# A change to a kernel

A Trainium2 kernel in raw Bass. Each change is traced through the code before it is run; then its result is given, and at the end why.

## The inputs

From the reference program:

~~~python
D_MODEL = 1024
BATCH = 1
SEQ = 512
DEPTH = 2
D_RNN = 1024
RNN_BLOCKS = 16
RNN_BLOCK = D_RNN // RNN_BLOCKS
CONV_WIDTH = 4
LRU_C = 8.0
N_HEADS = 16
QK_NOPE = 64
QK_ROPE = 32
V_HEAD = 64
Q_LORA = 384
KV_LORA = 256
ROPE_THETA = 10000.0
Q_BLOCK = 128
D_MIX = N_HEADS * V_HEAD
IN_WIDTH = 2 * D_RNN + Q_LORA + KV_LORA + QK_ROPE + 2 * D_MIX
D_FF = 3 * D_MODEL
FFN_CONV_WIDTH = 3
ALPHA = (2 * DEPTH) ** 0.25
BETA = (8 * DEPTH) ** -0.25
EPS = 1e-6
NEG_INF = -1e30
HY_WIDTH = D_MODEL // 4
HY_GROUPS = 4
ATT_WIDTH = D_MODEL // 2
ATT_HEADS = 4
ATT_HEAD_DIM = ATT_WIDTH // (2 * ATT_HEADS)
POOL_WINDOWS = (2, 4, 8, 16)
POOL_WIDTH = D_MODEL - HY_WIDTH - ATT_WIDTH
POOL_GROUP = POOL_WIDTH // len(POOL_WINDOWS)
IN_WIDTH_2 = 3 * HY_WIDTH + 3 * ATT_WIDTH + POOL_WIDTH
ROPE_THETA_2 = 500000.0
ROPE_DIM = ATT_HEAD_DIM // 4
HY_EMB = 33
HY_BANDS = (HY_EMB - 1) // 2
HY_FILTER_HIDDEN = 64
HY_DECAY_TARGET = 1e-2
HY_FAST_DECAY = 0.3
HY_SLOW_DECAY = 1.5
HY_SHIFT = 0.0
def setup_inputs(seed=0):
    out = dict(first_inputs(seed))
    for name, value in second_inputs(seed + 1).items():
        if name != "x":
            out[name + "_2"] = value
    return out
def setup_inputs(seed=0):
    import zlib
    import numpy as np
    out = dict(_drawn_inputs(seed))
    spreads = {}
    factors = {'gx_b': 8.0,
     'ga_b': 27.099,
     'q_norm_g': 8.0,
     'kv_norm_g': 8.0,
     'ffn_conv_b': 3.672,
     'hy_conv_b_2': 3.948,
     'hy_fb1_2': 6.194,
     'hy_freq1_2': 5.392,
     'hy_fb2_2': 4.656,
     'hy_freq2_2': 5.101,
     'att_lq1_2': 7.924,
     'att_lk1_2': 5.522,
     'att_lk2_2': 11.13,
     'att_subln_g_2': 3.466,
     'pool_b_2': 7.706,
     'pool_scale_2': 4.454,
     'moe_bgc_2': 7.952,
     'moe_bgf_2': 25.298,
     'ple_bg_2': 26.165,
     'att_lq2_2': 4.401}
    for name, (base, spread) in spreads.items():
        noise = np.random.default_rng([zlib.crc32(name.encode()), seed]).standard_normal(out[name].shape)
        drawn = base * np.exp(spread * noise) if base else spread * noise
        out[name] = jnp.asarray(drawn.astype(out[name].dtype))
    for name, factor in factors.items():
        out[name] = (out[name] * factor).astype(out[name].dtype)
    return out
~~~

## The kernel

This version passes the check below. Parts that the changes do not touch are left out, as marked.

~~~python
from contextlib import ExitStack
import numpy as np
import concourse.bass as bass
from concourse import mybir
F32 = mybir.dt.float32
F32R = mybir.dt.float32r
I32 = mybir.dt.int32
ALU = mybir.AluOpType
ACT = mybir.ActivationFunctionType
AXX = mybir.AxisListType.X
ds = bass.ds
P = 128
S = 512
D = 1024
DEPTH = 2
HEAD = 1
C8 = D // P
ALPHA = float((2 * DEPTH) ** 0.25)
HEADS = 16
NOPE, ROPE, VH = 64, 32, 64
QC, KVC = 3, 2
FF = 3 * D
FC = FF // P
SCALE1 = float((NOPE + ROPE) ** -0.5)
EPS1 = 1e-6
PAIRS = HEADS // 2
# ... lines 27 to 59 left out
    at, out = 0, {}
# ... lines 61 to 70 left out
        self.sem, self.n, self.off = sem, 0, 0
# ... lines 72 to 76 left out
    def step(self, eng, ins):
        self.inc(ins)
        eng.wait_ge(self.sem, self.now())
# ... lines 80 to 92 left out
    def at(self, name, kb, shape, dt=F32):
        size = int(np.prod(shape[1:])) * 4
        off = self.base + int(kb * 1024)
        assert off + size <= self.end, (name, off + size - self.end)
        return self.nc.alloc_sbuf_tensor_at(name, shape, dt, offset=off)
class Shared:
    def __init__(self, nc, mem, ps):
        self.ps = ps
# ... lines 101 to 112 left out
def load_unit(sp, sem, ring, d_w, slot, unit):
    sp.dma_start(ring[:, slot, :], d_w[ds(unit, 1)].rearrange("a p n -> p (a n)")).then_inc(sem[f"w_in{slot}"], 16)
def split_unit(g, nc, sem, sh, slot, split_slot, n, apart=None):
# ... lines 116 to 135 left out
def split_units(g, nc, sem, sh, start, stop):
    def split(n, arrived, slot, split_slot):
        if arrived is not None:
            g.wait_ge(sem[f"w_in{slot}"], arrived)
# ... lines 140 to 156 left out
def split_apart(g, nc, sem, sh, n, apart):
    if n >= RAW:
        g.wait_ge(sem[f"w_in{n % RAW}"], n // RAW * 16)
# ... lines 160 to 164 left out
def unit_products(pe, nc, sem, sh, xh, xl, bank, n, parity, first=True, last=True, ready=None, order=range(8), apart=None):
# ... lines 166 to 168 left out
        if ready is not None and k in ready:
            pe.wait_ge(sem[ready[k][0]], ready[k][1])
        mm = three(nc, bank, wh[:, k, :], wl[:, k, :], xh[:, k, :], xl[:, k, :],
                   first and k == order[0], last and k == order[-1])
    mm.then_inc(sem["unit_done"], 1)
def two_units(pe, nc, sem, sh, xh, xl, banks, n, parity, ready, order=tuple(range(C8)), at_first=1):
# ... lines 175 to 184 left out
    def at(name, value):
        return value + layer * per_layer[name]
    return at
def shifted_norm(nc, sem, sh, r, z0, x0, t0, ident, ones_c, ones_d, eps, eps_copy, gain, shift, sqb, sqa, za, tk, of_x):
    ps, z, xh, xl = sh.ps, sh.z, sh.xh, sh.xl
# ... lines 190 to 277 left out
    class Scalar:
        def residual(self, act, m):
            if m:
                act.wait_ge(sem["t_taken"], t0 + m)
            nc.scalar.activation(ps_res, xh[:, m, :], ACT.Copy, scale=ALPHA).then_inc(sem["t_ready"], 1)
# ... lines 283 to 291 left out
        def root(self, act):
            act.wait_ge(sem["var_ready"], r + 1)
            nc.scalar.activation(std, var, ACT.Sqrt, bias=eps).then_inc(sem["std_there"], 1)
        def normalise(self, act):
            for k in range(C8):
                act.wait_ge(sem["zn_ready"], r * C8 + k + 1)
                nc.scalar.activation(xh[:, k, :], z[:, k, :], ACT.Identity, scale=gain(k), bias=shift(k))
                nc.scalar.activation(z[:, k, :], z[:, k, :], ACT.Identity, scale=gain(k), bias=shift(k)).then_inc(sem["xa_ready"], 1)
# ... lines 300 to 313 left out
def entry_sums(nc, sem, sh, r, x0, ident, ones_d, bias, shift_b, eps, sqb, sqa, tk):
    ps, z = sh.ps, sh.z
    ps_bias, ps_sums, ps_sq, ps_sq7, ps_delta = ps[:, 7, 256:256 + C8], ps[:, 1, 0:4 * C8], ps[:, 3, 0:4], ps[:, 2, 0:4], ps[:, 4, :]
    delta, square, var, std, rstd, part = (tk[:, n, :] for n in range(6))
    class Tensor:
        def mean_bias(self, pe):
            nc.tensor.matmul(ps_bias, ones_d, bias, start=True, stop=True).then_inc(sem["bias_mm"], 1)
# ... lines 321 to 336 left out
    class Vector:
        def shift(self, dve, do):
# ... lines 339 to 341 left out
            do(V.tensor_scalar(shift_b, bias, part[:, 0:1], None, ALU.subtract))
# ... lines 343 to 354 left out
    class Scalar:
        def rows(self, act, gain, zn):
# ... lines 357 to 361 left out
            for k in range(C8 + 1):
                if k < C8:
                    act.wait_ge(sem["zn_ready"], zn + k + 1)
                    nc.scalar.activation(z[:, k, :], z[:, k, :], ACT.Identity, scale=gain(k), bias=shift_b[:, k:k + 1]
# ... lines 366 to 369 left out
            nc.scalar.activation(std, var, ACT.Sqrt, bias=eps).then_inc(sem["std_there"], 1)
# ... lines 371 to 380 left out
def entry_norm(nc, sem, sh, ident, par, g0, b0, tk):
    ps, z, xh, xl = sh.ps, sh.z, sh.xh, sh.xl
# ... lines 383 to 388 left out
        V = nc.vector
# ... lines 390 to 396 left out
    def scalar(act):
        for k in range(C8):
            act.wait_ge(sem["in_rows"], k + 1)
            g, b = par[:, g0 + k:g0 + k + 1], par[:, b0 + k:b0 + k + 1]
            nc.scalar.activation(xh[:, k, :], z[:, k, :], ACT.Identity, scale=g, bias=b)
            nc.scalar.activation(z[:, k, :], z[:, k, :], ACT.Identity, scale=g, bias=b).then_inc(sem["xa_ready"], 1)
# ... lines 403 to 410 left out
STREAM_SEMS = [f"w_in{j}" for j in range(RAW)] + ["w_turn", "w_hi", "w_split", "unit_done"]
# ... lines 412 to 418 left out
def first_block(nc, mem, sh, d_x, d_pos, d_cst, d_w, d_gw, d_par, d_par2):
    with ExitStack() as ctx:
        ps, xh, xl = sh.ps, sh.xh, sh.xl
        at = mem.at
# ... lines 423 to 427 left out
        gate_r = at("gate_r", 80, [P, C8, S])
        merged_h = at("merged_h", 80, [P, C8, S], F32R)
        rnn_in = at("rnn_in", 96, [P, C8, S])
        vals = at("vals", 112, [P, 4, D])
# ... lines 432 to 438 stand in the diff
        m2b = at("m2b", 188, [P, PAIRS - EARLY, S])
        tx = at("tx", 88, [P, 2, S])
        ta = at("ta", 92, [P, 2, S])
# ... lines 442 to 454 left out
        lru = at("lru", 203.9375, [P, 6, C8])
# ... lines 456 to 464 left out
        names = (STREAM_SEMS + SHIFT_SEMS + ["z_ready", "x_ready", "xa_ready", "sqrt_there",
                 "gw_in", "par_in", "cst_in", "pos_in", "first_in0", "first_in1", "first_in2", "first_in3", "first_hi0", "first_hi1",
                 "first_xh", "first_xl", "consts", "x_in0", "x_in1", "x_in2", "x_in3",
                 "lat_evac", "x_tap", "conv_ready", "lat_sq", "lat_mm", "lat_std", "lat_rstd", "lat_ready",
                 "kpe_ready", "dve_step", "ang_ready", "sin_ready", "abs_ready", "expl_ready", "lru_ready", "half_ready",
                 "gate_mm", "gate_sig", "a_ready", "th_ready", "w1_ready", "m2_ready", "mu_ready", "g_ready", "rnn_done",
# ... lines 471 to 473 left out
        sem, sem_range = sems(nc, ctx, names)
# ... lines 475 to 478 left out
        def col(layer, name, k=0):
            return one(pars[layer], k + PAR1[name][0])
        SCORE_BANK, SCORE_AT = (0, 0, 1, 2), (0, P, 0, 0)
# ... lines 482 to 485 left out
        def gate_unit(p, which):
            base = U_ATT + PER_PAIR * p
            return base + which + (1 if p < PAIRS - 1 else 0)
# ... lines 489 to 494 left out
        def v_bank(t):
            return (t + 2) % 4
        def g_bank(m):
# ... lines 498 to 503 stand in the diff
                              ones_d[:, :], eps[:, 3:4], eps[:, 2:3],
                              lambda k, layer=layer, n=n: col(layer, f"ln{n + 1}_g", k), lambda k, layer=layer, n=n: col(layer, f"ln{n + 1}_b", k),
                              sqb, sqa[:, :], za[:, :], tk, n == 1) for layer in range(DEPTH) for n in range(2)]
# ... lines 507 to 510 left out
        with nc.Block() as block:
            @block.sync
            def _(sp):
# ... lines 514 to 531 left out
                for layer in range(DEPTH):
                    at = counts(layer, PER1)
                    gates_from = U_X // 2
                    if layer:
                        stream_units(sp, sem, sh.ring, d_w, 0, layer * U1, layer * U1 + gates_from)
# ... lines 537 to 543 stand in the diff
                        sp.wait_ge(sem["shift_mm"], 2 * DEPTH)
                        sp.dma_start(par2[:, :], d_par2[0:1].rearrange("a p n -> p (a n)")).then_inc(sem["par_in"], 16)
                    stream_units(sp, sem, sh.ring, d_w, 0, layer * U1 + U_DOWN + 3 * DOWN_PER, layer * U1 + U1)
                sp.wait_ge(sem["par_in"], 16 * DEPTH + 16)
                for j in range(SPLIT, RAW):
                    sp.wait_ge(sem[f"w_in{j}"], DEPTH * U1 // RAW * 16)
            @block.gpsimd
            def _(g):
                nc.gpsimd.memset(ones_d[:, :], 1.0 / D).then_inc(sem["consts"], 1)
# ... lines 553 to 565 left out
                for layer in range(DEPTH):
                    for n, (first, per_chunk) in enumerate(((U_OUT, 1), (U_DOWN, DOWN_PER))):
# ... lines 568 to 583 left out
            def _(pe):
                pe.sem_inc(sem["unit_done"], SPLIT)
                for layer in range(DEPTH):
# ... lines 587 to 603 left out
                        for k in range(QC):
                            mm = nc.tensor.matmul(ps[:, 5, :], ones_d[:, :], lat_sq[:, KVC + k, :], start=(k == 0), stop=(k == QC - 1))
                        mm.then_inc(sem["lat_mm"], 1)
                    def rnn_gates(p):
# ... lines 608 to 616 stand in the diff
                        for t in range(4):
                            tok = slice(t * P, t * P + P)
                            if c:
                                pe.wait_ge(sem["v_ready"], at("v_ready", t + 1))
                            else:
                                pe.wait_ge(sem["conv_ready"], at("conv_ready", t + 5))
# ... lines 623 to 627 left out
                    for m in range(C8):
                        if m < 4:
                            pe.wait_ge(sem["lat_evac"], at("lat_evac", m + 3))
                        else:
                            pe.wait_ge(sem["conv_ready"], at("conv_ready", m - 3))
# ... lines 633 to 664 left out
                    def scores(h):
# ... lines 666 to 668 left out
                        for i, b in enumerate(ORDER):
# ... lines 670 to 686 left out
                                    mm = nc.tensor.transpose(ps[:, bank, to:to + P], pb[:, h % 2, PB_AT[b] + j * P:PB_AT[b] + j * P + P], ident)
                            mm.then_inc(sem["t_mm"], 1)
                    def weigh(p):
                        pe.wait_ge(sem["pt_ready"], at("pt_ready", 6 * p + 6))
# ... lines 691 to 697 stand in the diff
                    def project_early(p):
                        n = qk_unit(p + 1)
                        pe.wait_ge(sem["w_split"], at("w_split", n + 1))
# ... lines 701 to 713 left out
                    pe.wait_ge(sem["gate_sig"], at("gate_sig", 2 * PAIRS))
# ... lines 715 to 724 left out
                    for p in range(PAIRS):
                        h, more = 2 * p, p < PAIRS - 1
# ... lines 727 to 758 left out
                    pe.wait_ge(sem["merged"], at("merged", PAIRS - 1))
                    for m in range(C8):
                        if m >= 4:
                            pe.wait_ge(sem["z_ready"], at("z_ready", m - 3))
                        unit(ps[:, m % 4, :], U_OUT + m, m % 2, merged_h, merged_l,
                             ready={C8 - 1: ("merged", at("merged", PAIRS))} if m == 0 else None)
# ... lines 765 to 796 left out
            def _(act):
# ... lines 798 to 806 left out
                for layer in range(DEPTH):
                    at = counts(layer, PER1)
                    act.wait_ge(sem["abs_ready"], at("abs_ready", 1))
                    nc.scalar.activation(lru[:, 1, :], lru[:, 0, :], ACT.Exp, scale=-1.0).then_inc(sem["expl_ready"], 1)
# ... lines 811 to 817 left out
                    def rnn_gates(p):
                        i = p % 2
                        act.wait_ge(sem["gate_mm"], at("gate_mm", 2 * p + 1))
                        if p >= 2:
                            act.wait_ge(sem["w1_ready"], at("w1_ready", p - 1))
# ... lines 823 to 838 stand in the diff
                        nc.scalar.activation(rnn_in[:, m, :], ps[:, x_bank(m), :], ACT.Identity, scale=col(layer, "conv_w", 3 * C8 + m),
                                             bias=col(layer, "conv_b", m)).then_inc(sem["x_tap"], 1)
                        if m == 0:
                            for n, (bank, width) in enumerate(((4, KVC * P), (5, QC * P))):
                                act.wait_ge(sem["lat_mm"], at("lat_mm", n + 1))
                                nc.scalar.activation(stat[:, n, :], ps[:, bank, :], ACT.Sqrt, scale=float(D) / width,
                                                     bias=eps[:, 3:4]).then_inc(sem["lat_std"], 1)
# ... lines 846 to 850 left out
                    for c in range(KVC):
                        for t in range(4):
# ... lines 853 to 856 left out
                            nc.scalar.activation(vals[:, t, c * S:c * S + S], ps[:, v_bank(t), :], ACT.Copy
                                                 ).then_inc(sem["v_ready"], 1)
                        rnn_gates(C8 - 2 + c)
                    for p in range(PAIRS):
                        act.wait_ge(sem["m2_ready"], at("m2_ready", p + 1))
                        nc.scalar.activation(m2(p), m2(p), ACT.Sqrt).then_inc(sem["mu_ready"], 1)
                    act.wait_ge(sem["w1_ready"], at("w1_ready", PAIRS))
# ... lines 864 to 866 left out
                    def evac_q(h, bank):
# ... lines 868 to 871 left out
                        nc.scalar.activation(qt[0:64, h % 2, :], ps[0:64, bank, :], ACT.Copy, scale=SCALE1).then_inc(sem["qn_ready"], 1)
# ... lines 873 to 876 left out
                    def expo(h):
                        for i, b in enumerate(ORDER):
                            act.wait_ge(sem["nmax_ready"], at("nmax_ready", 4 * h + (i + 1 if i < 2 else 4)))
                            n, c = (b + 1) * P, h % 4 * 4 + b
                            nc.scalar.activation(pb[:, h % 2, PB_AT[b]:PB_AT[b] + n], ps[:, SCORE_BANK[b], SCORE_AT[b]:SCORE_AT[b] + n],
                                                 ACT.Exp, bias=small[:, 1, c:c + 1], accum_out=small[:, 2, c:c + 1]
                                                 ).then_inc(sem["p_ready"], 1)
                    def evac_pt(h):
                        for i, (bank, first, n, _) in enumerate(PT_DONE):
# ... lines 886 to 896 left out
                    for p in range(PAIRS):
                        h, more = 2 * p, p < PAIRS - 1
# ... lines 899 to 902 left out
                        if p == 0:
                            act.wait_ge(sem["rnn_done"], at("rnn_done", PAIRS))
# ... lines 905 to 909 left out
                        nc.scalar.activation(tb[:, :], ps[:, 6, :], ACT.Tanh, scale=0.5).then_inc(sem["gb_sig"], 1)
                        evac_pt(h + 1)
                        act.wait_ge(sem["unit_done"], at("unit_done", SPLIT + gate_unit(p, 1) + 1))
                        nc.scalar.activation(tga[:, :], ps[:, 7, :], ACT.Tanh, scale=0.5).then_inc(sem["ga_sig"], 1)
                    norm = norms[2 * layer][2]
                    act.wait_ge(sem["y_taken"], at("y_taken", PAIRS))
# ... lines 916 to 923 left out
                    with act.Fori(0, FC // 4) as i:
                        for j in range(4):
                            f = i * 4 + j
                            act.wait_ge(sem["ff_done"], at("ff_done", HEAD + (f - 1 if j else f)))
                            for half in range(2):
                                act.wait_ge(sem["unit_done"], at("unit_done", SPLIT + f * 2 + (U_UP + half + 1)))
                                nc.scalar.activation(taps[:, j % 2, half, :], ps[:, 2 * j + half, :], ACT.Identity,
                                                     scale=col(layer, "ffw", f + (2 * 2 * FC + half * FC)),
                                                     bias=col(layer, "ffb", f + half * FC)).then_inc(sem["ff_tap"], 1)
# ... lines 933 to 945 left out
            def _(dve):
# ... lines 947 to 958 left out
                upper = slice(64, P)
                ang, n, r = angles[upper, 0, :], angles[upper, 1, :], angles[upper, 2, :]
                step.step(dve, nc.vector.tensor_copy(ang, pos[upper, :]))
                step.step(dve, nc.vector.tensor_scalar(ang, ang, cst[upper, fr:fr + 1], None, ALU.mult))
# ... lines 963 to 968 left out
                step.step(dve, nc.vector.tensor_scalar(rope[upper, :], rope[upper, :], cst[upper, sg:sg + 1], None, ALU.mult))
                for layer in range(DEPTH):
                    at = counts(layer, PER1)
                    V = nc.vector
                    par = pars[layer]
# ... lines 974 to 977 left out
                    lam = par[:, PAR1["lam"][0]:PAR1["lam"][0] + C8]
                    L = [lru[:, n, :] for n in range(6)]
                    step.step(dve, V.tensor_scalar(L[2], lam, -1.0, None, ALU.mult))
                    V.tensor_tensor(L[0], L[2], lam, ALU.max).then_inc(sem["abs_ready"], 1)
                    g0 = PAR1["gx_b"][0]
                    V.tensor_scalar(half_b[:, :], par[:, g0:g0 + 2 * C8], 0.5, None, ALU.mult).then_inc(sem["half_ready"], 1)
# ... lines 984 to 1004 left out
                    def conv(m):
                        dve.wait_ge(sem["x_tap"], at("x_tap", m + 1))
                        for s in (1, 2, 3):
                            out = rnn_in[:, m, s:]
# ... lines 1009 to 1012 left out
                            else:
                                ins.then_inc(sem["conv_ready"], 1)
# ... lines 1015 to 1017 left out
                    def latent(n, k):
                        t, name = ((kvraw, "kv_g"), (qraw, "q_g"))[n]
                        dve.wait_ge(sem["lat_rstd"], at("lat_rstd", n + 1))
                        step.step(dve, V.scalar_tensor_tensor(t[:, k, :], t[:, k, :], col(layer, name, k), stat[:, n, :],
                                                              ALU.mult, ALU.mult))
# ... lines 1023 to 1036 stand in the diff
                            latent_rstd(0)
                        if m == 2:
                            latent(0, 0)
                            latent(0, 1)
# ... lines 1041 to 1044 left out
                        if m >= 2:
                            gated_input(m - 2)
                    gated_input(6)
                    gated_input(7)
# ... lines 1049 to 1056 stand in the diff
                    def rotate_q(h, bank):
                        buf = h % 2
                        if buf:
                            dve.wait_ge(sem["unit_done"], at("unit_done", SPLIT + qk_unit(h // 2) + 1))
# ... lines 1061 to 1069 left out
                    def row_max(h):
# ... lines 1071 to 1075 left out
                        for b in (3, 2):
                            dve.wait_ge(sem["s_mm"], at("s_mm", 4 * h + 4 - b))
                            own = ps[:, SCORE_BANK[b], b * P:b * P + P]
                            step.step(dve, V.tensor_tensor(own, own, mask, ALU.add))
                            top(b)
                        dve.wait_ge(sem["s_mm"], at("s_mm", 4 * h + 4))
                        for b in (0, 1):
                            at_ = SCORE_AT[b] + b * P
                            own = ps[:, SCORE_BANK[b], at_:at_ + P]
                            step.step(dve, V.tensor_tensor(own, own, mask, ALU.add))
# ... lines 1086 to 1120 left out
                    for p in range(PAIRS):
                        h, more = 2 * p, p < PAIRS - 1
# ... lines 1123 to 1137 left out
                    take(PAIRS - 1)
                    merge(PAIRS - 1)
# ... lines 1140 to 1174 left out
HW, AW, PW = D // 4, D // 2, D // 4
AHEADS = 4
HYC, AC, PC = HW // P, AW // P, PW // P
# ... lines 1178 to 1185 left out
EW_UP, EW_DOWN = C8 * 2 * DE, EC * D
# ... lines 1187 to 1190 left out
UP_PARTS = EW_UP // D
# ... lines 1192 to 1205 left out
PAR2, NPAR2 = columns([("hw", 9 * HYC), ("hb", 3 * HYC), ("fb1", 1), ("fr1", 1), ("fb2", 1), ("fr2", 1),
                       ("bias", HYC), ("lq1", 1), ("lq2", 1), ("lk1", 1), ("lk2", 1), ("lam0", 1), ("lam1", 1),
# ... lines 1208 to 1235 left out
def second_block(nc, mem, sh, sems_before, d_cst, d_tab, d_w, first_unit, d_par, d_p, d_pw, d_rt, d_eu, d_ed, xrows, ypicks, out):
    with ExitStack() as ctx:
        ps, z, xh, xl = sh.ps, sh.z, sh.xh, sh.xl
# ... lines 1239 to 1246 left out
        qk = at_("qk", 92, [P, 2 * AC, S])
# ... lines 1248 to 1279 left out
        apart, par, ones_d, eps, tk1 = sh.apart, sh.par2, sh.ones_d, sh.eps, sh.tk
# ... lines 1281 to 1332 left out
        sem, sem_range = sems(nc, ctx, names)
# ... lines 1334 to 1355 left out
        entry = entry_norm(nc, sem, sh, sh.cst[:, 0:P], par, PAR2["in_g"][0], PAR2["in_b"][0], tk1)
# ... lines 1357 to 1360 left out
        with nc.Block() as block:
            @block.sync
            def _(sp):
                for layer in range(DEPTH):
# ... lines 1365 to 1402 left out
                    if layer + 1 < DEPTH:
                        sp.dma_start(par[:, :], d_par[layer + 1:layer + 2].rearrange("a p n -> p (a n)")).then_inc(sem["par_in2"], 16)
# ... lines 1405 to 1521 left out
            def _(pe):
                pe.sem_inc(sem["unit_done"], SPLIT)
                for layer in range(DEPTH):
                    at = counts(layer, PER2)
                    T = nc.tensor
# ... lines 1527 to 1545 left out
                    for n in range(2 * AC):
# ... lines 1547 to 1549 left out
                        if n == 0:
# ... lines 1551 to 1558 left out
                            T.matmul(ps[:, 7, 0:2], ones[:, :], lamt[:, 0:2], start=True, stop=True).then_inc(sem["lam_mm"], 1)
# ... lines 1560 to 1628 left out
                    def scores(n):
# ... lines 1630 to 1637 left out
                        for c in range(2):
                            q, own, kl = stacks[h][c], slice(64 * c, 64 * c + 64), stacks[h][4]
# ... lines 1640 to 1863 left out
            def _(act):
                for layer in range(DEPTH):
# ... lines 1866 to 1886 left out
                    for n in range(2 * AC):
                        act.wait_ge(sem["unit_done"], at("unit_done", SPLIT + V_QK + n + 1))
                        A(qk[:, n, :], ps[:, n % 4, :], ACT.Copy, scale=0.125 if n < AC else 1.0).then_inc(sem["proj_evac2"], 1)
                        if n == 1:
                            act.wait_ge(sem["lam_mm"], at("lam_mm", 1))
                            A(lamt[:, 2:4], ps[:, 7, 0:2], ACT.Exp).then_inc(sem["lam_exp"], 1)
# ... lines 1893 to 1896 left out
                    def stack_high(h):
# ... lines 1898 to 1909 left out
                        A(kb[64:P, :], qk[64:P, AC + h, :], ACT.Copy).then_inc(sem["st_hi"], 1)
# ... lines 1911 to 1928 left out
                    def expo(n):
# ... lines 1930 to 1932 left out
                        for c in range(2):
                            A(pexp[:, n % 2, c, :], ps[:, 2 * (n % 2) + c, :], ACT.Exp,
                              bias=small[:, n % 2, 2 + c:3 + c], accum_out=small[:, n % 2, 4 + c:5 + c]
# ... lines 1936 to 1941 left out
                    def head_out(n):
# ... lines 1943 to 1947 left out
                        A(osb[:, h % 2, b, :], ps[:, 5, 0:P], ACT.Copy, scale=r).then_inc(sem["o_sc"], 1)
# ... lines 1949 to 1954 left out
                        if n == 3:
                            act.wait_ge(sem["norm_raw"], at("norm_raw", 1))
                            A(lamt[:, 6:8], lamt[:, 6:8], ACT.Sqrt, bias=eps[:, 1:2]).then_inc(sem["norm_std"], 1)
# ... lines 1958 to 1982 left out
                    for m in range(C8):
# ... lines 1984 to 1986 left out
                        if m == 2:
                            act.wait_ge(sem["p_in"], at("p_in", 32))
                            A(early_ph[:, :, :], early_p[:, :, :], ACT.Copy, scale=0.5).then_inc(sem["pt_hi"], 1)
# ... lines 1990 to 1999 left out
                    A(pT_h[:, :, :], pT[:, :, :], ACT.Copy, scale=0.5).then_inc(sem["pt_hi"], 1)
# ... lines 2001 to 2009 left out
                    for m in range(C8):
# ... lines 2011 to 2014 left out
                        A(to, ps[:, m % 4, :], ACT.Tanh, scale=0.5, bias=half_b[:, m:m + 1]).then_inc(sem["pg_sig"], 1)
# ... lines 2016 to 2019 left out
                        if m == RANK_AT:
                            act.wait_ge(sem["r_max"], at("r_max", 1))
                            A(rtr[:, 1, :, 0:4], rtr[:, 1, :, 0:4], ACT.Exp).then_inc(sem["r_exp"], 1)
                            act.wait_ge(sem["r_max"], at("r_max", 2))
                            A(rtr[:, 6, :, 0:1], rtr[:, 6, :, 0:1], ACT.Exp).then_inc(sem["r_exp"], 1)
                        for n in ROWS_AT.get(m, ()):
                            rows_evac(n)
                    def weights_high(j, parts):
# ... lines 2028 to 2033 left out
                        for u in parts:
# ... lines 2035 to 2037 left out
                            A(ew_h[:, n % HI_SLOTS, :], ew[:, b, u * D:u * D + D], ACT.Copy).then_inc(sem["e_hi"], 1)
# ... lines 2039 to 2065 left out
                    for c in range(4):
# ... lines 2067 to 2070 left out
                        A(tk[:, 3, c:c + 1], tk[:, 2, c:c + 1], ACT.Sqrt, scale=1.0 / D, bias=eps[:, 0:1]).then_inc(sem["tk_std"], 1)
                    if layer + 1 < DEPTH:
                        act.wait_ge(sem["par_in2"], at("par_in2", 32))
                    for i, k in enumerate(LAST_FIRST):
# ... lines 2075 to 2081 left out
                        if layer + 1 < DEPTH or i % 2 == 0:
                            A(z[:, k, :], ps[:, k, :], ACT.Identity, scale=g_, bias=b_).then_inc(sem["xa_ready"], 1)
            @block.vector
            def _(dve):
                step = Count(sem["dve_step2"])
                dve.sem_inc(sem["z_ready"], C8)
                for layer in range(DEPTH):
# ... lines 2089 to 2143 left out
                    def rotated(n):
# ... lines 2145 to 2147 left out
                        V.tensor_tensor(qk[:, n, :], stat[:, n % 2, :], tmp[:, n % 2, :], ALU.add).then_inc(sem["qk_ready"], 1)
# ... lines 2149 to 2171 left out
                    def stack_low(h):
# ... lines 2173 to 2179 left out
                        V.tensor_tensor(kl[64:P, :], qk[64:P, AC + h, :], kb[64:P, :], ALU.subtract).then_inc(sem["st_lo"], 1)
# ... lines 2181 to 2227 left out
                            do(V.tensor_scalar(tmp[:, c, :], hy[:, 4 + c, :], col("bias", c), None, ALU.mult))
# ... lines 2229 to 2382 left out
                    for q in range(2):
                        part = slice(4 * q, 4 * q + 4)
# ... lines 2385 to 2400 left out
                    def weights_low(j, parts):
                        b = j % EW_BUFS
                        for u in parts:
                            n = UP_PARTS * j + u
                            dve.wait_ge(sem["e_hi"], at("e_hi", n + 1))
                            V.tensor_tensor(ew_l[:, b, u * D:u * D + D], ew[:, b, u * D:u * D + D], ew_h[:, n % HI_SLOTS, :], ALU.subtract
# ... lines 2407 to 2461 left out
                    def row_sum(c):
# ... lines 2463 to 2465 left out
                        V.tensor_scalar(tk[:, 1, c:c + 1], tk[:, 0, c:c + 1], -1.0 / D, None, ALU.mult).then_inc(sem["tk_mean"], 1)
# ... lines 2467 to 2477 left out
                    for i, k in enumerate(LAST_FIRST):
# ... lines 2479 to 2486 left out
def build(nc, d, out):
    with ExitStack() as ctx:
        ps = ctx.enter_context(nc.psum_tensor("ps", [P, 8, S], F32))
        mem = Memory(nc)
        sh = Shared(nc, mem, ps)
        sem_range = first_block(nc, mem, sh, d["x"], d["pos"], d["cst"], d["w"], d["gw"], d["par1"], d["par2"])
        xrows = nc.dram_tensor("xrows", (S, D), F32, kind="Internal").ap()
        ypicks = nc.dram_tensor("ypicks", (PICKS, D), F32, kind="Internal").ap()
        second_block(nc, mem, sh, sem_range, d["cst2"], d["tab"], d["w"], DEPTH * U1, d["par2"], d["p"], d["pw"], d["rt"], d["eu"], d["ed"], xrows, ypicks, out)
def _blocks(w):
    k, m = w.shape
    return w.reshape(k // P, P, m // P, P).transpose(2, 1, 0, 3)
def _units(w):
    b = _blocks(w)
    m, p, k, n = b.shape
    return b.reshape(m, p, k // 8, 8 * n).transpose(0, 2, 1, 3).reshape(m * (k // 8), p, 8 * n)
def _cols(v):
    return np.asarray(v).reshape(-1, P).T
# ... lines 2505 to 2510 stand in the diff
    for l in range(DEPTH):
        w_in = a["w_in"][l]
        q0 = 2 * D
        kv0 = q0 + QC * P
        r0 = kv0 + KVC * P
        ga0 = r0 + ROPE
        gb0 = ga0 + D
# ... lines 2518 to 2546 stand in the diff
    out["gw"] = np.stack(gw)
    out["par1"] = np.stack(par)
    out["x"] = np.asarray(a["x"])[0].T.reshape(C8, P, S).transpose(1, 0, 2)
    out["pos"] = np.repeat(np.asarray(a["positions"]).reshape(1, S), P, 0)
    cst = np.zeros((P, NCST), np.float32)
# ... lines 2552 to 2558 left out
def _rows(v, rows=P):
    v = np.asarray(v, np.float32)
    v = v.reshape(v.shape[0], -1)
    return np.concatenate([v, np.zeros((P - v.shape[0], v.shape[1]), np.float32)], 0)
def _wide_units(w):
    return w.reshape(-1, 2, P, S).transpose(0, 2, 1, 3).reshape(-1, P, 2 * S)
def _tables():
# ... lines 2566 to 2568 left out
    fwd = np.concatenate([np.cos(ang), np.sin(ang)], 1)
    b = fwd.reshape(4, P, 2 * NF, P).transpose(2, 1, 0, 3)
    dft = b.reshape(NF, 2, P, 4 * P).transpose(0, 2, 1, 3).reshape(NF, P, 8 * P)
    idft = _wide_units(np.concatenate([np.cos(ang).T, np.sin(ang).T], 0) / S)
    cst = {}
    cst["ident"] = np.eye(P)
    perm = np.zeros((P, P))
    rd = 64 // 4
    cos, sin = np.ones((P, S)), np.zeros((P, S))
    inv = (500000.0 ** (-np.arange(0, rd, 2) / rd)).astype(np.float32)
    a = (t.astype(np.float32)[None, :] * inv[:, None]).astype(np.float64)
# ... lines 2580 to 2585 left out
    cst["perm"], cst["trig"] = perm, np.concatenate([cos, sin], 1)
    tt = np.linspace(0.0, 1.0, S, dtype=np.float32)
    wp = (np.float32(2 * np.pi) * t.astype(np.float32) / np.float32(S)).astype(np.float32)
    bands = np.linspace(1e-4, (FEMB - 1) // 2 - 1, (FEMB - 1) // 2, dtype=np.float32)
    za = (wp[:, None] * bands[None, :]).astype(np.float64)
    cst["z"] = _rows(np.concatenate([tt[:, None], np.cos(za), -np.sin(za)], 1).T)
    deltas = np.linspace(np.log(1e-2) / 1.5, np.log(1e-2) / 0.3, HW)
    win = np.exp(-tt.astype(np.float64)[:, None] * np.abs(deltas)[None, :])
    cst["win"] = win.reshape(4, P, HW).transpose(1, 0, 2).reshape(P, 4 * HW)
    icnt = np.zeros((P, PC, S))
    for g, w in enumerate((2, 4, 8, 16)):
        lo, hi = np.clip(t - w // 2, 0, S - 1), np.clip(t + w // 2 - 1, 0, S - 1)
        icnt[64 * (g % 2):64 * (g % 2) + 64, g // 2] = 1.0 / (hi - lo + 1)
    cst["icnt"] = icnt.reshape(P, PC * S)
    return dft, idft, cst
def _second_layout(a):
    out = {}
    dft, idft, cst = _tables()
    cst["out_g"], cst["out_b"] = _cols(a["ln2_g_2"][DEPTH - 1]), _cols(a["ln2_b_2"][DEPTH - 1])
    out["tab"] = np.concatenate([cst[n] for n in TAB], 1).astype(np.float32)
    out["cst2"] = np.concatenate([cst[n] for n in CST2], 1).astype(np.float32)
    w2, par, ple, expert_up, expert_down = [], [], [], [], []
    for l in range(DEPTH):
        w_in = a["w_in_2"][l]
# ... lines 2610 to 2612 left out
        proj = _units(w_in[:, :v0])
        hyena, query = proj[:3 * HYC][list(HY_ORDER)], proj[3 * HYC:]
        w2 += [_units(w_in[:, p0:]), query, _wide_units(w_in[:, v0:p0]), hyena[:HY_EARLY],
               dft.astype(np.float32), hyena[HY_EARLY:], idft.astype(np.float32), _units(a["w_out_2"][l]), _units(a["ple_wg_2"][l])]
        b = _blocks(a["ple_wp_2"][l])
        ple.append(b.reshape(2, 4, P, 2 * P).transpose(0, 2, 1, 3).reshape(2, P, 8 * P))
        up = np.concatenate([a["moe_w1_2"][l], a["moe_w3_2"][l]], -1).reshape(EXPERTS, C8, P, 2 * DE).transpose(0, 2, 1, 3)
        down = a["moe_w2_2"][l].reshape(EXPERTS, EC, P, D).transpose(0, 2, 1, 3)
        expert_up.append(up.reshape(ROWS_E, EW_UP))
        expert_down.append(down.reshape(ROWS_E, EW_DOWN))
        lam0 = 0.8 - 0.6 * np.exp(-0.3 * l)
        full = lambda v: np.full((P, 1), v, np.float32)
        pw = []
        for n in range(PC):
            m = np.zeros((P, P), np.float32)
            m[:64, :64], m[64:, 64:] = a["pool_w_2"][l][2 * n], a["pool_w_2"][l][2 * n + 1]
            pw.append(m)
        router = np.concatenate([a["moe_wgc_2"][l], a["moe_wgf_2"][l]], 1)
        parts = {
            "hw": _cols(a["hy_conv_w_2"][l]), "hb": _cols(a["hy_conv_b_2"][l]),
            "fb1": _rows(a["hy_fb1_2"][l]), "fr1": _rows(a["hy_freq1_2"][l]),
            "fb2": _rows(a["hy_fb2_2"][l]), "fr2": _rows(a["hy_freq2_2"][l]),
            "bias": _cols(a["hy_bias_2"][l]),
            "lq1": _rows(a["att_lq1_2"][l]), "lq2": _rows(a["att_lq2_2"][l]),
            "lk1": _rows(a["att_lk1_2"][l]), "lk2": _rows(a["att_lk2_2"][l]),
            "lam0": full(lam0), "lam1": full(1.0 - lam0), "sub_g": _cols(a["att_subln_g_2"][l]),
            "pool_b": _cols(a["pool_b_2"][l]), "pool_s": _cols(a["pool_scale_2"][l]),
            "ln1_g": _cols(a["ln1_g_2"][l]), "ln1_b": _cols(a["ln1_b_2"][l]),
            "in_g": _cols(a["ln2_g_2"][l - 1] if l else a["ln0_g_2"]),
            "in_b": _cols(a["ln2_b_2"][l - 1] if l else a["ln0_b_2"]), "ple_b": _cols(a["ple_bg_2"][l]),
            "rbias": np.repeat(np.concatenate([a["moe_bgc_2"][l], a["moe_bgf_2"][l]])[None], P, 0),
            "fw1": _rows(a["hy_fw1_2"][l]), "fw2": _rows(a["hy_fw2_2"][l]), "fw3": _rows(a["hy_fw3_2"][l]),
            "poolw": np.concatenate(pw, 1),
            "router": router.reshape(C8, P, 20).transpose(1, 0, 2).reshape(P, C8 * 20),
        }
        par.append(np.concatenate([parts[n] for n in PAR2], 1))
    out["w"] = w2
    out["pw"] = np.concatenate(ple, 0)
    out["eu"], out["ed"] = np.concatenate(expert_up, 0), np.concatenate(expert_down, 0)
    tok = np.arange(P, dtype=np.float32)[:, None]
    every = lambda v: np.repeat(np.asarray(v, np.float32)[None], P, 0)
# ... lines 2654 to 2656 left out
    out["rt"] = np.concatenate([route[n] for n in RT], 1).astype(np.float32)
    out["par2"] = np.stack(par)
    out["p"] = a["p_2"][:, 0].transpose(0, 2, 1).reshape(DEPTH, 2, P, S).transpose(0, 2, 1, 3)
    return out
def _layout(inputs):
    a = {k: np.asarray(v) for k, v in inputs.items()}
    first, second = _first_layout(a), _second_layout(a)
    out = {**first, **second}
    out["w"] = np.concatenate(first["w"] + second["w"] + [np.zeros((RAW, P, 8 * P), np.float32)], 0)
    return {k: np.ascontiguousarray(v) for k, v in out.items()}
def kernel(**inputs):
# ... lines 2668 to 2671 left out
    d = {k: nc.dram_tensor("in_" + k, v.shape, mybir.dt.from_np(v.dtype), kind="ExternalInput").ap()
# ... lines 2673 to 2677 left out
    return np.ascontiguousarray(y.transpose(1, 0, 2).reshape(D, S).T).reshape(1, S, D)
~~~

## The check

Each version is built for the chip and then run in the instruction-level simulator with its race detector on. The run must end, and the outputs must be finite and agree with the reference within bounds. A version can fail by a data race, a semaphore race, a deadlock, NaN or inf, wrong values, a read of memory that it has not written, or a refusal by the build. The simulator fills memory that was never written with NaN and refuses most reads of bytes that still belong to an earlier tile.

## Change 1, to the kernel above

~~~diff
--- before.py
+++ after.py
@@ -432,7 +432,9 @@
         merged_l = at("merged_l", 128, [P, C8, S], F32R)
         lat_h = at("lat_h", 144, [P, KVC + QC, S], F32R)
         lat_l = at("lat_l", 154, [P, KVC + QC, S], F32R)
-        gw = at("gw", 64, [P, PAIRS, 2, P])
+        gw = at("gw", 64, [P, PAIRS, 2, 64])
+        w1_first = at("w1_first", 68, [P, S])
+        th = at("th", 70, [P, S])
         lat_sq = at("lat_sq", 166, [P, KVC + QC, S])
         av = at("av", 128, [P, PAIRS, S])
         m2a = at("m2a", 164, [P, EARLY, S])
@@ -498,6 +500,8 @@
             return (m + 2) % 4 if m < EARLY else (4, 3)[m - EARLY]
         def m2(p):
             return m2a[:, p, :] if p < EARLY else m2b[:, p - EARLY, :]
+        def w1(p):
+            return rnn_in[:, p - 1, :] if p else w1_first[:, :]
         ident = cst[:, CST["ident"][0]:CST["ident"][0] + P]
         mask = cst[:, CST["mask"][0]:CST["mask"][0] + P]
         norms = [shifted_norm(nc, sem, sh, 2 * layer + n, (2 * layer + n) * C8, (2 * layer + n) * C8, layer * C8, ident, ones_c[:, :],
@@ -537,7 +541,7 @@
                         sp.wait_ge(sem["x_ready"], at("x_ready", 0))
                     else:
                         sp.wait_ge(sem["first_xl"], C8)
-                    sp.dma_start(gw[:, :, :, :], d_gw[layer * PAIRS:layer * PAIRS + PAIRS].rearrange("a p (k m) -> p a k m", m=P)
+                    sp.dma_start(gw[:, :, :, :], d_gw[layer * PAIRS:layer * PAIRS + PAIRS].rearrange("a p (k m) -> p a k m", m=64)
                                  ).then_inc(sem["gw_in"], 16)
                     stream_units(sp, sem, sh.ring, d_w, 0, layer * U1 + (gates_from if layer else 0), layer * U1 + U_DOWN + 3 * DOWN_PER)
                     if layer == DEPTH - 1:
@@ -608,9 +612,13 @@
                         pe.wait_ge(sem["conv_ready"], at("conv_ready", p + 1))
                         if p:
                             pe.wait_ge(sem["gate_sig"], at("gate_sig", 2 * p))
-                        for g in range(2):
-                            nc.tensor.matmul(ps[:, 6 + g, :], gw[:, p, g, :], rnn_in[:, p, :], start=True, stop=True
-                                             ).then_inc(sem["gate_mm"], 1)
+                        upper, lower = slice(0, 64), slice(64, P)
+                        nc.tensor.matmul(ps[upper, 6, :], gw[upper, p, 0, :], rnn_in[upper, p, :], start=True, stop=True)
+                        nc.tensor.matmul(ps[lower, 7, :], gw[lower, p, 0, :], rnn_in[lower, p, :], start=True, stop=True)
+                        nc.tensor.matmul(ps[lower, 6, :], gw[upper, p, 1, :], rnn_in[upper, p, :], start=True, stop=True
+                                         ).then_inc(sem["gate_mm"], 1)
+                        nc.tensor.matmul(ps[upper, 7, :], gw[lower, p, 1, :], rnn_in[lower, p, :], start=True, stop=True
+                                         ).then_inc(sem["gate_mm"], 1)
                     def values(c):
                         n = U_V + c
                         pe.wait_ge(sem["w_split"], at("w_split", n + 1))
@@ -691,7 +699,7 @@
                         for j in range(4):
                             for i in range(2):
                                 h = 2 * p + i
-                                mm = nc.tensor.matmul(ps[64 * i:64 * i + 64, 5, j * P:S], vals[:, j, h * VH:h * VH + VH],
+                                mm = nc.tensor.matmul(ps[64 - 64 * i:P - 64 * i, 5, j * P:S], vals[:, j, h * VH:h * VH + VH],
                                                       pt[:, i, PT_KEYS[j]:PT_KEYS[j] + (4 - j) * P], start=(j == 0), stop=(j == 3),
                                                       skip_group_check=True)
                         mm.then_inc(sem["y_mm"], 1)
@@ -823,16 +831,19 @@
                         nc.scalar.activation(tx[:, i, :], ps[:, 6, :], ACT.Tanh, scale=0.5, bias=half_b[:, p:p + 1]
                                              ).then_inc(sem["gate_sig"], 1)
                         act.wait_ge(sem["gate_mm"], at("gate_mm", 2 * p + 2))
-                        if p >= 2:
-                            act.wait_ge(sem["m2_ready"], at("m2_ready", p - 1))
                         nc.scalar.activation(ta[:, i, :], ps[:, 7, :], ACT.Tanh, scale=0.5, bias=half_b[:, C8 + p:C8 + p + 1]
                                              ).then_inc(sem["gate_sig"], 1)
                         act.wait_ge(sem["gate_sig"], at("gate_sig", 2 * p + 2))
-                        nc.scalar.activation(av[:, p, :], ta[:, i, :], ACT.Exp, scale=lru[:, 5, p:p + 1], bias=lru[:, 5, p:p + 1]
+                        upper, lower = slice(0, 64), slice(64, P)
+                        nc.scalar.activation(av[upper, p, :], ta[upper, i, :], ACT.Exp, scale=lru[upper, 5, p:p + 1], bias=lru[upper, 5, p:p + 1])
+                        nc.scalar.activation(av[lower, p, :], tx[lower, i, :], ACT.Exp, scale=lru[lower, 5, p:p + 1], bias=lru[lower, 5, p:p + 1]
                                              ).then_inc(sem["a_ready"], 1)
+                        if p:
+                            act.wait_ge(sem["m2_ready"], at("m2_ready", p))
+                        nc.scalar.activation(th[upper, :], ta[upper, i, :], ACT.Tanh, scale=lru[upper, 4, p:p + 1], bias=lru[upper, 4, p:p + 1])
+                        nc.scalar.activation(th[lower, :], tx[lower, i, :], ACT.Tanh, scale=lru[lower, 4, p:p + 1], bias=lru[lower, 4, p:p + 1]
+                                             ).then_inc(sem["th_ready"], 1)
                         act.wait_ge(sem["a_ready"], at("a_ready", 2 * p + 1))
-                        nc.scalar.activation(ta[:, i, :], ta[:, i, :], ACT.Tanh, scale=lru[:, 4, p:p + 1], bias=lru[:, 4, p:p + 1]
-                                             ).then_inc(sem["th_ready"], 1)
                         nc.scalar.activation(m2(p), av[:, p, :], ACT.Square).then_inc(sem["a_ready"], 1)
                     for m in range(C8):
                         act.wait_ge(sem["unit_done"], at("unit_done", SPLIT + U_X + m + 1))
@@ -1023,14 +1034,14 @@
                         split(t[:, k, :], lat_h[:, n * KVC + k, :], lat_l[:, n * KVC + k, :], "lat_ready")
                     def gated_input(p):
                         i = p % 2
-                        dve.wait_ge(sem["gate_sig"], at("gate_sig", 2 * p + 1))
-                        dve.wait_ge(sem["gate_mm"], at("gate_mm", 2 * p + 2))
-                        dve.wait_ge(sem["conv_ready"], at("conv_ready", p + 1))
-                        V.scalar_tensor_tensor(rnn_in[:, p, :], tx[:, i, :], 1.0, rnn_in[:, p, :], ALU.add, ALU.mult
+                        upper, lower = slice(0, 64), slice(64, P)
+                        dve.wait_ge(sem["gate_sig"], at("gate_sig", 2 * p + 2))
+                        V.scalar_tensor_tensor(w1(p)[lower, :], tx[upper, i, :], 1.0, rnn_in[upper, p, :], ALU.add, ALU.mult)
+                        V.scalar_tensor_tensor(w1(p)[upper, :], ta[lower, i, :], 1.0, rnn_in[lower, p, :], ALU.add, ALU.mult
                                                ).then_inc(sem["w1_ready"], 1)
                         dve.wait_ge(sem["th_ready"], at("th_ready", p + 1))
                         dve.wait_ge(sem["a_ready"], at("a_ready", 2 * p + 2))
-                        V.scalar_tensor_tensor(m2(p), m2(p), 1.0, ta[:, i, :], ALU.add, ALU.mult).then_inc(sem["m2_ready"], 1)
+                        V.scalar_tensor_tensor(m2(p), m2(p), 1.0, th[:, :], ALU.add, ALU.mult).then_inc(sem["m2_ready"], 1)
                     for m in range(C8):
                         conv(m)
                         if m == 1:
@@ -1049,8 +1060,8 @@
                     def recurrence(p):
                         dve.wait_ge(sem["mu_ready"], at("mu_ready", p + 1))
                         dve.wait_ge(sem["w1_ready"], at("w1_ready", p + 1))
-                        step.step(dve, V.scalar_tensor_tensor(rnn_in[:, p, :], rnn_in[:, p, :], 0.5, m2(p), ALU.mult, ALU.mult))
-                        step.step(dve, V.tensor_tensor_scan(m2(p), av[:, p, :], rnn_in[:, p, :], 0.0, ALU.mult, ALU.add))
+                        step.step(dve, V.scalar_tensor_tensor(w1(p), w1(p), 0.5, m2(p), ALU.mult, ALU.mult))
+                        step.step(dve, V.tensor_tensor_scan(m2(p), av[:, p, :], w1(p), 0.0, ALU.mult, ALU.add))
                     def rnn_out(p):
                         dve.wait_ge(sem["g_ready"], at("g_ready", p + 1))
                         V.tensor_tensor(gate_r[:, p, :], gate_r[:, p, :], m2(p), ALU.mult).then_inc(sem["rnn_done"], 1)
@@ -2505,6 +2516,9 @@
 def _swap(w):
     h = w.shape[-1] // 2
     return np.concatenate([w[..., h:], w[..., :h]], -1)
+def _cross(w):
+    w = np.asarray(w)
+    return w.reshape(*w.shape[:-1], -1, 2, 64)[..., ::-1, :].reshape(w.shape)
 def _first_layout(a):
     out = {}
     w1, gw, par = [], [], []
@@ -2518,29 +2532,29 @@
         wr = w_in[:, r0:ga0]
         tile = np.concatenate([np.zeros((D, 64), np.float32), wr, _swap(wr)], 1)
         order = [w_in[:, kv0:r0], tile, w_in[:, q0:kv0], w_in[:, 0:D]]
-        gate_a, gate_b = _units(w_in[:, ga0:gb0]), _units(w_in[:, gb0:])
+        gate_a, gate_b = _units(_cross(w_in[:, ga0:gb0])), _units(_cross(w_in[:, gb0:]))
         w1.append(_units(np.concatenate(order, 1)))
         uq = a["w_uq"][l].reshape(QC, P, HEADS, NOPE + ROPE)
         uq = np.concatenate([uq, _swap(uq[..., NOPE:])], -1)
         ukv = a["w_ukv"][l].reshape(KVC, P, HEADS, NOPE + VH)
         val = ukv[..., NOPE:].reshape(KVC, P, 2, S)
         w1.append(val.transpose(2, 1, 0, 3).reshape(2, P, KVC * S))
-        g_rnn, qk = _units(w_in[:, D:2 * D]), []
+        g_rnn, qk = _units(_cross(w_in[:, D:2 * D])), []
         for p in range(PAIRS):
             bl = [uq[c, :, 2 * p + h] for h in range(2) for c in range(QC)]
             bl += [ukv[c, :, 2 * p:2 * p + 2, :NOPE].reshape(P, P) for c in range(KVC)]
             qk.append(np.concatenate(bl, 1)[None])
-            tile = np.zeros((P, 2, P), np.float32)
-            for n, g in enumerate(("gx_w", "ga_w")):
-                tile[:64, n, :64], tile[64:, n, 64:] = a[g][l][2 * p], a[g][l][2 * p + 1]
-            gw.append(tile.reshape(P, 2 * P))
+            gw.append(np.concatenate([a[g][l][2 * p:2 * p + 2].reshape(P, 64) for g in ("gx_w", "ga_w")], 1))
         w1 += [g_rnn[:EARLY], qk[0], g_rnn[EARLY:]]
         for p in range(PAIRS):
             w1 += qk[p + 1:p + 2] + [gate_b[p:p + 1], gate_a[p:p + 1]]
-        w1.append(_units(a["w_out"][l]))
+        w1.append(_units(_cross(a["w_out"][l].T).T))
         up = _units(a["w_up"][l]).reshape(2, FC, P, 1024).transpose(1, 0, 2, 3).reshape(2 * FC, P, 1024)
         w1 += [up, _units(a["w_down"][l])]
-        par.append(np.concatenate([_cols(a[n][l]) for n in (
+        halves = [_cols(a[n][l]).reshape(2, 64, C8) for n in ("gx_b", "ga_b")]
+        own = {"gx_b": np.concatenate([halves[0][0], halves[1][0]], 0), "ga_b": np.concatenate([halves[1][1], halves[0][1]], 0),
+               "lru_lambda": _cols(_cross(a["lru_lambda"][l]))}
+        par.append(np.concatenate([own[n] if n in own else _cols(a[n][l]) for n in (
             "conv_w", "conv_b", "gx_b", "ga_b", "lru_lambda", "q_norm_g", "kv_norm_g", "ln1_g", "ln1_b", "ln2_g",
             "ln2_b", "ffn_conv_w", "ffn_conv_b")], 1))
     out["w"] = w1
~~~

### Trace

1. The diff, in order.
   - `gw` shrinks to `[P, PAIRS, 2, 64]`; `w1_first` at 68 and `th` at 70 are new.
   - `w1(p)` names `rnn_in[:, p - 1, :]`, or `w1_first` for p = 0.
   - The `gw` DMA regroups with m=64.
   - PE gates: four 64x64 products into banks 6 and 7 replace two 128x128.
   - `weigh`: heads swap halves of bank 5.
   - ScalarE gates: split Exp and Tanh, result in `th`, waits on `m2_ready` changed.
   - VectorE: `gated_input` writes `w1(p)` crosswise, before that waiting only on `gate_sig`; `recurrence` uses `w1(p)`.
   - Host: `_cross` on both output gates, `g_rnn`, `w_out` rows and `lru_lambda`; `gx_b`/`ga_b` mixed; `gw` repacked.

2. Space. `gw` takes 8·2·64·4 = 4096 bytes, 64 to 68 KiB. `w1_first` and `th` are 2048 bytes each, ending at 72. The old `gw` took 8192 bytes, also ending at 72, so no address is added. Lifetime is different: `w1_first` lives until the scan of `recurrence(0)`, past the last gate product. Whether another buffer starts in 68 to 70 before then is in left-out lines.

3. DMA shape. The host gives per pair two `[P, 64]` blocks joined to 128 columns. `"a p (k m) -> p a k m"`, m=64, gives k = 2, which matches. Row r < 64 of k = 0 is `gx_w[2p]`, r >= 64 is `gx_w[2p+1]`; k = 1 holds `ga_w`.

4. PE products, p = 0. Row tile 0 writes bank 6 upper (`gx` of block 0) and bank 6 lower (`ga` of block 0). Row tile 64 writes bank 7 lower (`gx` of block 1) and bank 7 upper (`ga` of block 1). Can two row tiles meet in one bank? The Trainium skill's PSUM page forbids different row tiles in one bank at once, while column tiles may share it. Row tile 0 touches only bank 6 and row tile 64 only bank 7. Each `start=True` clears only the quadrants it writes, so the third product does not disturb the first.

5. `gate_mm`. The third product makes it 2p+1 and the fourth 2p+2. At 2p+1, is all of bank 6 written? The first product precedes the third, and the skill's TensorE page has matmuls complete in program order. ScalarE may then read bank 6 while the fourth product writes bank 7, a different bank. For the next p, `gate_sig` 2p holds PE until both banks are read.

6. Biases. `tx` from bank 6 needs `gx_b` upper features on top and `ga_b` upper features below: `[halves[0][0], halves[1][0]]` is that. `ta` from bank 7 needs `ga_b` lower features on top and `gx_b` lower features below: `[halves[1][1], halves[0][1]]` is that. `half_b` takes both groups as 2·C8 columns from `gx_b`.

7. Decay. `lru` comes elementwise from crossed lambda, so its upper rows belong to lower features. `av[upper]` uses `ta[upper]` (`ga`, lower features); `av[lower]` uses `tx[lower]` (`ga`, upper features). `th` is alike. `av`, `th` and `m2` are all crossed, consistently.

8. Gated input. `w1(p)[lower]` takes `tx[upper]` and `rnn_in[upper]` (upper features), `w1(p)[upper]` takes `ta[lower]` and `rnn_in[lower]`. That is crossed as well. Do two SBUF inputs start in different quadrants? The first has 0 and 0, the second 64 and 64; the hang rule concerns only inputs, and the output's other quadrant enters just the holding rule.

9. Overwrite of `rnn_in[:, p-1]`. For p = 3, slot 2 is written. Its last readers were PE gates(2) and `gated_input(2)`. VectorE waits `gate_sig` 8, hence `gate_mm` 8, after PE gates(2). `gated_input(2)` is earlier on the same queue, with its reads ahead of the later write; this is a write after read, not the stale read the VectorE page warns of. For p = 7 slot 6 is the same. In the gate trips, slot p is only read in trip p. p = 0 writes `w1_first`.

10. The removed `conv_ready` wait. `gate_sig` 2p+2 follows `gate_mm`, which follows PE's `pe.wait_ge(sem["conv_ready"], at("conv_ready", p + 1))`. The dependence survives through two engines. The removed `gate_mm` wait covered the PE read of `rnn_in[p]`; it is implied likewise.

11. `tx`/`ta` slots. Before trip p = 2 writes slot 0, ScalarE waits `w1_ready` 1. Both VectorE reads of trip 0 belong to the two `w1` instructions, and the increment sits on the second, VectorE being strict FIFO. The removed `m2_ready` p-1 wait protected the tanh kept in `ta`; that value now lives in `th`. `gate_r` overlays both at 88 to 96 after `w1_ready` PAIRS, which covers VectorE's reads of them.

12. `th` has one slot. Trip p waits `m2_ready` p, the increment of `gated_input(p-1)`, its last reader. For p = 1 the wait is 1, for p = 7 it is 7. `th_ready` is on the second half and the first is ahead in the same FIFO. For same-engine reads, Exp waits `gate_sig` 2p+2 after both tanh results, and Square waits `a_ready` 2p+1 after both halves of `av`.

13. Can the stricter wait close a cycle? The printed tail shows `rnn_gates(C8 - 2 + c)`, so trips 6 and 7 follow the values; the earlier calls are left out, but the count suggests gates(m-2) after tap m. ScalarE in gates(m-2) then needs `gated_input(m-3)`, which VectorE runs after `conv(m-1)`. That needs tap m-1, already issued, and `th_ready` m-2 and `a_ready` 2(m-2), both from the previous gates. For gates(7), `gated_input(6)` needs only gates(6). No cycle appears.

14. First write into 68 to 72. On layer 0 the `gw` DMA waits `first_xl`, on layer 1 `x_ready`. `th` and `w1_first` are written after `gate_mm`, behind products that read `gw`. The PE wait on `gw_in` falls in left-out lines, but the products need it anyway, so the old occupant is gone by then.

15. `recurrence(p)` multiplies `w1(p)` in place with a step wait, then scans. p = 1 uses slot 0 and p = 2 slot 1; no call touches another's operand. The `w1_ready` p+1 wait covers both halves.

16. `weigh`: head 2p goes to 64:128, head 2p+1 to 0:64, matching crossed `gate_a`/`gate_b`. Bank 5 stays row-full (K = 128) with separate column halves, so each `start` clears its own quadrants. `gate_r` is crossed through `g_rnn`. The merge is then crossed in all terms, and `_cross(w_out.T).T` permutes rows equally. `_cross` on 1024 columns reshapes to (..., 8, 2, 64), swapping within each 128, the same pairs.

17. Weighing. No printed line fails. The riskiest access is the write of `w1(p)` over `rnn_in[:, p-1]`, closed by `dve.wait_ge(sem["gate_sig"], at("gate_sig", 2 * p + 2))` together with VectorE queue order. What stays open is the longer life of `w1_first` at 68 KiB against unseen buffers, and any unseen per-half handling of attention output. The forecast is a pass.

Verdict before the run: it passes the check (chance of passing: 82 in 100).

### Result

The version failed with a data race.

~~~text
RaceCondition: Single-core race (core 0)
WRITE(rnn_in_69) without proper synchronization with prior op READ(rnn_in_69) which is DVE instruction #104, but this WRITE is only synchronized with DVE instructions through #102.
Prior Instruction I-9223 : DVE TensorScalarPtr out=[dt.float32@rnn_in_69_set+2048:[[4096, 64], [1, 512]]] in=[dt.float32@ta_82_set+66048:[[1024, 64], [1, 512]], 1, dt.float32@rnn_in_69_set+264704:[[4096, 64], [1, 512]]] op0=AluOpType.add reverse0=False op1=AluOpType.mult reverse1=False apply_transpose=False is_tensor_scalar_addr=False is_scalar_tensor_tensor=True is_tensor_tensor_scan=False negate_second_output=False  update:S[w1_ready]++1
Current Instruction I-9228 : DVE TensorScalarPtr wait:S[gate_sig]>=14 out=[dt.float32@rnn_in_69_set+264704:[[4096, 64], [1, 512]]] in=[dt.float32@tx_81_set:[[1024, 64], [1, 512]], 1, dt.float32@rnn_in_69_set+3072:[[4096, 64], [1, 512]]] op0=AluOpType.add reverse0=False op1=AluOpType.mult reverse1=False apply_transpose=False is_tensor_scalar_addr=False is_scalar_tensor_tensor=True is_tensor_tensor_scan=False negate_second_output=False 
~~~

## Trying a fix

Offsets count elements, 4096 per partition row. DVE instruction #104 reads `rnn_in` at 264704 = 64 * 4096 + 5 * 512: the lower half of slot 5, in the second product of `gated_input(5)`. The current write covers the same half: it is the first product of `gated_input(6)`, with `gate_sig` at 14. That wait orders it only after DVE #102. The change moved the output to `w1(p)`, slot p - 1, and step 9 trusted queue order for this write after read. The last two calls follow `gated_input(5)` directly, so `gated_input(7)` over slot 6 has the same gap. A repair must wait for the previous trip's second product, which increments `w1_ready` to p. Waiting before the first write covers both halves and every trip.

~~~diff
--- before.py
+++ after.py
@@ -1037,4 +1037,6 @@
                         upper, lower = slice(0, 64), slice(64, P)
                         dve.wait_ge(sem["gate_sig"], at("gate_sig", 2 * p + 2))
+                        if p:
+                            dve.wait_ge(sem["w1_ready"], at("w1_ready", p))
                         V.scalar_tensor_tensor(w1(p)[lower, :], tx[upper, i, :], 1.0, rnn_in[upper, p, :], ALU.add, ALU.mult)
                         V.scalar_tensor_tensor(w1(p)[upper, :], ta[lower, i, :], 1.0, rnn_in[lower, p, :], ALU.add, ALU.mult
~~~

At trip p the wait counts one increment from each earlier `gated_input` of the layer, all issued before it on VectorE, so no cycle can form. It orders both reads of slot p - 1 before either write, for trips 6 and 7 as well. No semaphore total or space changes. The remaining risk is a fault that this one hid: `w1_first` or `th` may meet a buffer in left-out lines, or the crossed attention output may have an unseen reader. A pass is likely. Chance of passing: 85 in 100.

The patched version passed the check.

The pass confirms that the missing order was between the writes of `gated_input(p)` and the previous call's reads of the same slot, and shows no second fault under the check; the patched version was not run on a chip. The patch adds the order that the checker asks for and keeps the whole change. In earlier trips the wait probably repeats an order that left-out `conv` step waits give. "A repair must wait" is too narrow: an output in a slot that the previous call does not read would need no such wait. A wait for `m2_ready` at p, which follows the second product, would also serve.

## Why change 1 failed

The rule comes from the message: a VectorE write over bytes that an earlier VectorE instruction reads needs synchronization with that read, queue order not being enough. Before the change each call rewrote its own `rnn_in[:, p, :]` in place.

On a chip only the checker appears to object. The `m2(p)` instruction lies between and its output starts at partition 0; the write's starts at 64. The Trainium skill's VectorE page models it as held until every earlier Vector instruction has finished.

The trace in hindsight. Step 9 failed. It found the right pair of accesses, then closed it with "`gated_input(2)` is earlier on the same queue, with its reads ahead of the later write", taking issue order for an ordering the checker accepts. It tried p = 3 and declared "For p = 7 slot 6 is the same". The printed tail has no `conv` between the last calls; in earlier trips a `conv(m)` with its likely step waits stands there. Comparing the increment on the second `w1` instruction with the waits behind `gate_sig` would have shown the gap.

Step 17 named this access riskiest and again closed it by queue order, so its "No printed line fails" was false too. Step 8 mentioned the holding rule but never used it, though it bears on the chip.

To carry over. When a change makes a VectorE instruction write bytes that an earlier VectorE instruction reads, find a completion wait, direct or through later work, that covers that read for every trip, above all the last ones where the loop's interleaved work has ended.
